# A change to a kernel

A Trainium2 kernel in Tile for eight cores. Each change is traced through the code before it is run; then its result is given, and at the end why.

## The inputs

From the reference program:

~~~python
D_MODEL = 2048
BATCH = 1
SEQ = 256
DEPTH = 2
N_MIXERS = 2
N_SSM_LAYERS = (DEPTH + 1) // 2
N_ATTN_LAYERS = DEPTH // 2
SSM_EXPAND = 2
D_INNER = SSM_EXPAND * D_MODEL
SSM_HEAD_DIM = 64
SSM_HEADS = D_INNER // SSM_HEAD_DIM
SSM_GROUPS = 8
SSM_STATE = 128
CONV_WIDTH = 4
CHUNK = 128
CONV_DIM = D_INNER + 2 * SSM_GROUPS * SSM_STATE
IN_PROJ_DIM = D_INNER + CONV_DIM + SSM_HEADS
ATTN_GROUPS = ((128, 1), (512, 4), (2048, 16))
N_ATTN_GROUPS = len(ATTN_GROUPS)
HEADS_PER_GROUP = 16
ATTN_HEAD_DIM = 64
ATTN_WIDTH = HEADS_PER_GROUP * ATTN_HEAD_DIM
QKV_DIM = 3 * N_ATTN_GROUPS * ATTN_WIDTH
D_FF = 4 * D_MODEL
EPS = 1e-5
kernel_name = "hybrid_ssd_dilated_alibi_trunk"
_drawn_inputs = setup_float32
def setup_float32(seed: int = 0) -> dict:
    key = jax.random.key(0)
    ks = jax.random.split(key, 20)
    f32 = jnp.float32
    nS, nA, L = N_SSM_LAYERS, N_ATTN_LAYERS, DEPTH
    def normal(k, shape, scale):
        return jax.random.normal(k, shape, f32) * scale
    x = jax.random.normal(ks[0], (BATCH, SEQ, D_MODEL), f32)
    norm_mix = 1.0 + normal(ks[1], (L, D_MODEL), 0.02)
    norm_mlp = 1.0 + normal(ks[2], (L, D_MODEL), 0.02)
    ssm_w_in = normal(ks[3], (nS, D_MODEL, IN_PROJ_DIM), D_MODEL ** -0.5)
    ssm_conv_w = normal(ks[4], (nS, CONV_WIDTH, CONV_DIM), CONV_WIDTH ** -0.5)
    ssm_conv_b = normal(ks[5], (nS, CONV_DIM), 0.02)
    dt0 = jnp.exp(jax.random.uniform(ks[6], (nS, SSM_HEADS), f32,
                                     math.log(1e-3), math.log(1e-1)))
    ssm_dt_bias = dt0 + jnp.log(-jnp.expm1(-dt0))
    ssm_a_log = jnp.log(jax.random.uniform(ks[7], (nS, SSM_HEADS), f32, 1.0, 16.0))
    ssm_d = 1.0 + normal(ks[8], (nS, SSM_HEADS), 0.02)
    ssm_norm_w = 1.0 + normal(ks[9], (nS, D_INNER), 0.02)
    ssm_w_out = normal(ks[10], (nS, D_INNER, D_MODEL), D_INNER ** -0.5)
    attn_w_qkv = normal(ks[11], (nA, D_MODEL, QKV_DIM), D_MODEL ** -0.5)
    attn_w_o = normal(ks[12], (nA, ATTN_WIDTH, D_MODEL), ATTN_WIDTH ** -0.5)
    mlp_w1 = normal(ks[13], (L, D_MODEL, D_FF), D_MODEL ** -0.5)
    mlp_w2 = normal(ks[14], (L, D_FF, D_MODEL), D_FF ** -0.5)
    final_norm = 1.0 + normal(ks[15], (D_MODEL,), 0.02)
    return {"x": x, "norm_mix": norm_mix, "norm_mlp": norm_mlp,
            "ssm_w_in": ssm_w_in, "ssm_conv_w": ssm_conv_w, "ssm_conv_b": ssm_conv_b,
            "ssm_dt_bias": ssm_dt_bias, "ssm_a_log": ssm_a_log, "ssm_d": ssm_d,
            "ssm_norm_w": ssm_norm_w, "ssm_w_out": ssm_w_out,
            "attn_w_qkv": attn_w_qkv, "attn_w_o": attn_w_o,
            "mlp_w1": mlp_w1, "mlp_w2": mlp_w2, "final_norm": final_norm}
def setup_float32(seed=0):
    import zlib
    import numpy as np
    out = dict(_drawn_inputs(seed))
    spreads = {}
    factors = {'norm_mlp': 2.763, 'ssm_d': 5.63, 'ssm_norm_w': 3.545, 'final_norm': 2.749}
    for name, (base, spread) in spreads.items():
        noise = np.random.default_rng([zlib.crc32(name.encode()), seed]).standard_normal(out[name].shape)
        drawn = base * np.exp(spread * noise) if base else spread * noise
        out[name] = __import__('jax').numpy.asarray(drawn.astype(out[name].dtype))
    for name, factor in factors.items():
        out[name] = (out[name] * factor).astype(out[name].dtype)
    return out
def setup_inputs():
    return {k: jnp.asarray(v).astype(jnp.bfloat16) for k, v in setup_float32(0).items()}
~~~

## The kernel

This version passes the check below. Parts that the changes do not touch are left out, as marked.

~~~python
import numpy as np
import ml_dtypes
from concourse import mybir, bass
BF = mybir.dt.bfloat16
F32 = mybir.dt.float32
I32 = mybir.dt.int32
ACT = mybir.ActivationFunctionType
ALU = mybir.AluOpType
AX = mybir.AxisListType
CORES = ("core_a", "core_b", "hbm")
EPS = 1e-5
NEG = -1e30
DEPTH = 3
def input_shard_spec():
    return {
        "ssm_w_out": (None, CORES, None),
        "attn_w_o": (None, CORES, None),
        "mlp_w1": (None, None, CORES),
        "mlp_w2": (None, CORES, None),
    }
def _consts():
    i = np.arange(128)
    ident = np.eye(128)
# ... lines 24 to 44 left out
def kernel(tc, ins, outs):
    nc = tc.nc
    PS = bass.MemoryType.PSUM
# ... lines 48 to 53 left out
    with ExitStack() as es:
        P = es.enter_context(tc.tile_pool(name="p", bufs=1))
        W = es.enter_context(tc.tile_pool(name="w", bufs=1))
        T = es.enter_context(tc.tile_pool(name="t", bufs=2))
        ACC = es.enter_context(tc.tile_pool(name="acc", bufs=6, space=PS))
        SM = es.enter_context(tc.tile_pool(name="sm", bufs=2, space=PS))
        es.enter_context(nc.allow_low_precision("bf16 kernel"))
        ET = mybir.EngineType
        es.enter_context(tc.manual_schedule(engines={ET.PE, ET.Activation, ET.DVE, ET.SP}))
        def acc(shape, dt=F32, nm="acc"):
            return ACC.tile(shape, dt, name=nm, tag="acc")
        def sm(shape, dt=F32, nm="sm"):
            return SM.tile(shape, dt, name=nm, tag="sm")
        xf = []
        for h in range(2):
            t = W.tile([128, 2048], BF, name=f"xf{h}", tag=f"w2_3_{h}")
# ... lines 70 to 72 left out
        vn = P.tile([128, 128], BF, name="vn")
        vec = P.tile([128, 128], BF, name="vec")
        nc.vector.memset(vn[:], 0.0)
        nc.vector.memset(vec[:], 0.0)
        epst = P.tile([128, 1], F32, name="epst")
# ... lines 78 to 82 left out
        cm = P.tile([128, 528], BF, name="cm")
        aq.dma_start(out=cm[:], in_=d_main[:, :])
        ident, uincl, lstrict, meanm, sel = (cm[:, 0:128], cm[:, 128:256], cm[:, 256:384], cm[:, 384:512], cm[:, 512:528])
        aq.dma_start(out=vn[0:32, :], in_=ins["norm_mix"].rearrange("l (m p) -> (l m) p", p=128))
        warm = P.tile([128, 1], F32, name="warm")
        nc.scalar.activation(warm[:], epst[:], ACT.Sqrt)
        expd = P.tile([8, 512], BF, name="expd")
        hv = P.tile([128, 16], BF, name="hv")
# ... lines 91 to 102 left out
        dsk = P.tile([8, 1], BF, name="dsk")
# ... lines 104 to 107 left out
        def wload(out, in_):
            d = nc.sync.dma_start(out=out, in_=in_)
            while gate:
                tc.add_manual_dep(d.ins, gate.pop().ins.name,
                                  mybir.DependencyInfo(mybir.DependencyClass.Sync, mybir.DependencyReason.DATA), reason="after exchange")
            if len(chain) >= DEPTH:
                tc.add_manual_dep(d.ins, chain[-DEPTH].ins.name,
                                  mybir.DependencyInfo(mybir.DependencyClass.Sync, mybir.DependencyReason.DATA), reason="queue depth")
            chain.append(d)
        def wtile(tag, shape):
            return W.tile(shape, BF, name=tag, tag=tag)
        def kview(ap):
            return ap.rearrange("(k p) c -> p k c", p=128)
        wx = []
        for q in range(4):
            t = wtile(f"s{q}", [128, 4, 512])
            wload(out=t[:], in_=kview(win[0, q * 512:(q + 1) * 512, bass.ds(pid * 512 + 4096, 512)]))
            wx.append(t)
            if q == 0:
                nc.sync.dma_start(out=xf[1][:], in_=ins["x"][0, 128:256, :])
        wdt = wtile("wdt", [128, 16, 8])
        wload(out=wdt[:], in_=kview(win[0, :, bass.ds(pid * 8 + 10240, 8)]))
        wbc = []
        for b in range(2):
            t = wtile(f"bc{b}", [128, 16, 128])
            wload(out=t[:], in_=kview(win[0, :, bass.ds(pid * 128 + 8192 + b * 1024, 128)]))
            wbc.append(t)
        xo = W.tile([32, 2048], BF, name="xo", tag="w2_2_1")
        nc.sync.dma_start(out=xo[:], in_=ins["x"][0].rearrange("(h t) f -> h t f", h=2)[:, bass.ds(pid * 16, 16), :])
        wz = []
        for q in range(4):
            t = wtile(f"s{4 + q}", [128, 4, 512])
            wload(out=t[:], in_=kview(win[0, q * 512:(q + 1) * 512, bass.ds(pid * 512, 512)]))
            wz.append(t)
        wout = []
        for n in range(4):
            t = wtile(f"wo{n}", [128, 4, 512])
            wload(out=t[:], in_=kview(ins["ssm_w_out"][0, :, n * 512:(n + 1) * 512]))
            wout.append(t)
        def load_mlp(l, w1, w2):
            for fh in range(2):
                for q in range(4):
                    t = wtile(f"w1_{fh}_{q}", [128, 4, 512])
                    w1[fh][q] = t
                    wload(out=t[:], in_=kview(ins["mlp_w1"][l, q * 512:(q + 1) * 512, fh * 512:(fh + 1) * 512]))
                    yield 1
            for n in range(4):
                for q in range(2):
                    t = wtile(f"w2_{n}_{q}", [128, 4, 512])
                    w2[n][q] = t
                    wload(out=t[:], in_=kview(ins["mlp_w2"][l, q * 512:(q + 1) * 512, n * 512:(n + 1) * 512]))
                    yield 1
        rsb = [P.tile([128, 2048], BF, name=f"rsb{h}") for h in range(2)]
        agb = [P.tile([128, 8, 256], BF, name=f"agb{h}") for h in range(2)]
        shared = [t[:] for t in rsb + agb]
        cc = es.enter_context(tc.collective(replica_groups=[list(range(8))], shared_outs=shared, sems=24))
        sems = list(cc.sems)
        def do_ag(h, src):
            s = sems.pop(0)
            inc = cc.remote_dma_broadcast_einops(agb[h][:], src[:], remote_sem=s, repeat="R p f -> S p R f")
            cc.wait_inc(s, inc, acquire=[agb[h][:]])
        def do_rs2(h, c, src, cut=1024):
            s = sems.pop(0)
            cs = slice(cut, 2048) if c else slice(0, cut)
            inc = cc.remote_dma_broadcast_einops(rsb[h][:, cs], src[:, cs], remote_sem=s, rearrange="R (S a) f -> S (R a) f")
            cc.wait_inc(s, inc, acquire=[rsb[h][:, cs]])
        def do_rs(h, src):
            s = sems.pop(0)
            inc = cc.remote_dma_broadcast_einops(rsb[h][:], src[:], remote_sem=s, rearrange="R (S a) f -> S (R a) f")
            cc.wait_inc(s, inc, acquire=[rsb[h][:]])
        def rsqrt(out, ms, scale, n, tg):
            v = T.tile([128, n], F32, name="rv", tag="rv" + tg)
            nc.scalar.activation(v[:], ms, ACT.Sqrt, scale=scale, bias=epst[:])
            nc.vector.reciprocal(out, v[:])
        def rsqrt_dve(out, ms, scale, n, tg, fill=None):
            v = T.tile([128, n], F32, name="rv", tag="rv" + tg)
            w = T.tile([128, n], F32, name="rw", tag="rw" + tg)
            nc.vector.tensor_scalar(v[:], ms, scale, EPS, op0=ALU.mult, op1=ALU.add)
            nc.vector.tensor_scalar(out.bitcast(I32), v[:].bitcast(I32), -0.5, 1597463007.0, op0=ALU.mult, op1=ALU.add)
            step = (lambda: next(fill, None)) if fill is not None else (lambda: None)
            step()
            for _ in range(2):
                nc.vector.scalar_tensor_tensor(w[:], out, -0.5, out, op0=ALU.mult, op1=ALU.mult)
                step()
                nc.vector.tensor_tensor(w[:], w[:], v[:], op=ALU.mult)
                step()
                nc.vector.scalar_tensor_tensor(out, w[:], 1.5, out, op0=ALU.add, op1=ALU.mult)
        dgx = []
        def xin(h):
            jk = T.tile([128, 2048], BF, name="jk", tag="y4", bufs=2)
            ss = T.tile([128, 4], F32, name="ss")
            for c in range(2):
                ca, cb = c * 1024, c * 1024 + 512
                nc.scalar.activation(jk[:, ca:ca + 512], xf[h][:, ca:ca + 512], ACT.Square, accum_out=ss[:, 2 * c:2 * c + 1])
                nc.vector.scalar_tensor_tensor(jk[:, cb:cb + 512], xf[h][:, cb:cb + 512], 1.0, xf[h][:, cb:cb + 512],
                                               op0=ALU.mult, op1=ALU.mult, accum_out=ss[:, 2 * c + 1:2 * c + 2])
            st = T.tile([128, 1], F32, name="st")
            nc.vector.tensor_reduce(st[:], ss[:], axis=AX.X, op=ALU.add)
            r0 = T.tile([128, 1], F32, name="r0")
            rsqrt(r0[:], st[:], 1.0 / 2048, 1, f"x{h}")
            d = T.tile([128, 128], BF, name="dgx")
            nc.vector.tensor_scalar(d[:], ident, r0[:], None, op0=ALU.mult)
            dgx.append(d)
        def preload(func):
            nc.scalar.activation(warm[:], epst[:], func)
        def xtrans(h):
            for i in range(8):
                pt = acc([128, 2, 128], nm="pt")
                for k in range(2):
                    c = i * 2 + k
                    nc.tensor.matmul(pt[:, k], lhsT=xf[h][:, c * 128:(c + 1) * 128], rhs=dgx[h][:], start=True, stop=True)
                dst = agb[h][:].rearrange("p a b -> p (a b)")[:, i * 256:(i + 1) * 256].rearrange("p (k t) -> p k t", k=2)
                if i % 2 == 0:
                    nc.vector.tensor_tensor(dst, pt[:], vt[:, i * 2:i * 2 + 2].unsqueeze(2).broadcast_to([128, 2, 128]), op=ALU.mult)
                else:
                    for k in range(2):
                        nc.scalar.activation(dst[:, k], pt[:, k], ACT.Copy, scale=vt[:, i * 2 + k:i * 2 + k + 1])
        def warmup(n):
            pw_ = sm([128, 128], F32, "pwarm")
            for _ in range(n):
                nc.tensor.matmul(pw_[:], lhsT=vec0[:], rhs=vec0[:], start=True, stop=True)
        vec0 = P.tile([128, 128], BF, name="vec0")
# ... lines 230 to 232 left out
        vt = P.tile([128, 128], F32, name="vt")
# ... lines 234 to 238 left out
        xT = P.tile([128, 2, 16, 16], F32, name="xT")
        def xown():
            px = acc([128, 16, 32], nm="px")
            for m in range(16):
                nc.tensor.matmul(px[:, m, :], lhsT=xo[:, m * 128:(m + 1) * 128], rhs=cm[0:32, 0:32], start=True, stop=True)
            for h in range(2):
                nc.vector.tensor_copy(xT[:, h], px[:, :, h * 16:(h + 1) * 16])
        NS = [None, None]
        LAST = [None, None]
        def norm1q(h):
            sq = T.tile([128, 16, 16], BF, name="sq", tag=f"sq{h}", bufs=1)
            nc.scalar.activation(sq[:], xT[:, h], ACT.Square)
            NS[h] = [sq, None]
        def norm1g(h, g0):
            gx = T.tile([128, 16, 16], F32, name="gx", tag=f"gx{h}", bufs=1)
            nc.vector.tensor_tensor(gx[:], xT[:, h], vt[:, g0:g0 + 16].unsqueeze(2).broadcast_to([128, 16, 16]), op=ALU.mult)
            NS[h][1] = gx
        def norm1s(h):
            sq, _ = NS[h]
            sqs = T.tile([128, 16], BF, name="sqs", tag=f"sqs{h}", bufs=1)
            nc.vector.tensor_reduce(sqs[:], sq[:].rearrange("p m t -> p t m"), axis=AX.X, op=ALU.add)
            NS[h][0] = sqs
        def norm2(h, f):
            sqs, gx = NS[h]
            pst = sm([128, 16], F32, "pst")
            nc.tensor.matmul(pst[:], lhsT=meanm, rhs=sqs[:], start=True, stop=True)
            r = T.tile([128, 16], F32, name="r", tag=f"r{h}")
            f(r[:], pst[:], 1.0, 16, f"n{h}")
            hm = T.tile([128, 256], BF, name="hm", tag=f"hm{h}", bufs=1)
            LAST[0] = nc.vector.tensor_tensor(hm[:].rearrange("p (m t) -> p m t", m=16), gx[:], r[:].unsqueeze(1).broadcast_to([128, 16, 16]), op=ALU.mult)
            return hm
        def hk0(h, k):
            return agb[h][:].rearrange("p a b -> p (a b)")[:, k * 128:(k + 1) * 128]
        def hk(h, k):
            return agb[h][:, :, k * 16:(k + 1) * 16]
        ngA = P.tile([128, 8], F32, name="ngA")
        dch = P.tile([128, 4], F32, name="dch")
        dgD = P.tile([128, 4, 128], BF, name="dgD")
        dgW = wtile("dgb", [128, 24, 128])
# ... lines 278 to 296 left out
        uT = P.tile([128, 6, 260], BF, name="uT")
        nc.vector.memset(uT[:, :, 0:4], 0.0)
        state = P.tile([128, 512], BF, name="state")
        def b3(ap, n, m):
            return ap.unsqueeze(2).broadcast_to([128, n, m])
        R = [{}, {}]
        def dt2(h):
# ... lines 304 to 307 left out
            d0 = T.tile([128, 8], F32, name="d0")
            nc.vector.tensor_tensor(d0[:], pdt[:], hv[:, 0:8], op=ALU.add)
            dt = r["dt"] = T.tile([128, 8], F32, name="dt")
            nc.scalar.activation(dt[:], d0[:], ACT.Softplus)
            a = T.tile([128, 8], F32, name="a")
            nc.vector.tensor_tensor(a[:], dt[:], ngA[:], op=ALU.mult)
            ah = r["ah"] = T.tile([128, 8], BF, name="ah")
            nc.vector.tensor_copy(ah[:], a[:])
            al = r["al"] = T.tile([128, 8], BF, name="al")
            nc.vector.tensor_tensor(al[:], a[:], ah[:], op=ALU.subtract)
        def dt3(h):
# ... lines 319 to 325 left out
            ec = r["ec"] = T.tile([128, 16], F32, name="ec")
            nc.scalar.activation(ec[:], pc[:], ACT.Exp)
            aU = r["aU"] = T.tile([128, 2, 8, 128], BF, name="aU", tag="y4", bufs=2)
# ... lines 329 to 331 left out
        def dt4(h):
            r = R[h]
            LT = r["LT"] = T.tile([128, 8, 128], BF, name="LT", tag="b2", bufs=5)
            for g in range(2):
                pl = acc([128, 4, 128], nm="pl")
                for v in range(2):
                    nc.tensor.matmul(pl[:], lhsT=lstrict, rhs=r["aU"][:, v, g * 4:(g + 1) * 4, :], start=v == 0, stop=v == 1)
                nc.scalar.activation(LT[:, g * 4:(g + 1) * 4], pl[:], ACT.Exp)
        def s1x(h):
            o = 4 + h * 128
            pxx = acc([128, 4, 128], nm="pxx")
            for k in range(16):
                for m in range(4):
                    nc.tensor.matmul(pxx[:, m], lhsT=wx[k // 4][:, k % 4, m * 128:(m + 1) * 128], rhs=hk0(h, k),
                                     start=(k == 0 and m == 0), stop=k == 15, skip_group_check=True)
                    yield 1
            nc.scalar.activation(uT[:, 0:4, o:o + 128], pxx[:], ACT.Copy)
        def s1bc(h):
            o = 4 + h * 128
            pbc = acc([128, 2, 128], nm="pbc")
            for b in range(2):
                for k in range(16):
                    nc.tensor.matmul(pbc[:, b], lhsT=wbc[b][:, k, :], rhs=hk0(h, k),
                                     start=(k == 0 and b == 0), stop=k == 15, skip_group_check=True)
                    yield 1
            nc.vector.tensor_copy(uT[:, 4:6, o:o + 128], pbc[:])
        def s1z(h):
            r = R[h]
            pz = acc([128, 4, 128], nm="pz")
            for k in range(16):
                for m in range(4):
                    nc.tensor.matmul(pz[:, m], lhsT=wz[k // 4][:, k % 4, m * 128:(m + 1) * 128], rhs=hk0(h, k),
                                     start=(k == 0 and m == 0), stop=k == 15, skip_group_check=True)
                    yield 1
            zs = r["zs"] = T.tile([128, 4, 128], BF, name="zs", tag="b1", bufs=6)
            nc.scalar.activation(zs[:], pz[:], ACT.Silu)
        def conv(h):
            o = 4 + h * 128
            xs = R[h]["xs"] = T.tile([128, 6, 128], BF, name="xs")
            for g, ms in enumerate(((4, 5), (0, 1, 2, 3))):
                pcv = acc([128, 4, 128], nm="pcv")
                for i, m in enumerate(ms):
                    for t in range(4):
                        nc.tensor.matmul(pcv[:, i], lhsT=dgW[:, t * 6 + m, :], rhs=uT[:, m, o - 3 + t:o + 125 + t],
                                         start=t == 0, stop=t == 3)
                for i, m in enumerate(ms):
                    nc.scalar.activation(xs[:, m], pcv[:, i], ACT.Silu, bias=vt[:, 104 + m:105 + m])
        def ssd1(h):
# ... lines 380 to 383 left out
            cbm = T.tile([128, 128], BF, name="cbm")
            nc.vector.tensor_tensor(cbm[:], pcb[:], uincl, op=ALU.mult)
            M = r["M"] = T.tile([128, 8, 128], BF, name="M", tag="b2", bufs=5)
# ... lines 387 to 390 left out
            if h == 0:
                nc.tensor.transpose(pxt[:, 4], xs[:, 4], ident)
                btk = r["btk"] = T.tile([128, 128], BF, name="btk", tag="b1", bufs=6)
                nc.scalar.copy(btk[:], pxt[:, 4])
            xdt = r["xdt"] = T.tile([128, 512], BF, name="xdt", tag="b1", bufs=6)
            nc.vector.tensor_tensor(xdt[:].rearrange("p (j d) -> p j d", j=8), pxt[:, 0:4].rearrange("p m (j d) -> p (m j) d", d=64),
                                    b3(dt[:], 8, 64), op=ALU.mult)
        def ssd2(h):
            r = R[h]
            xs, ec, M, xdt = r["xs"], r["ec"], r["M"], r["xdt"]
            py = acc([128, 512], nm="py")
            for m in range(4):
                nc.tensor.matmul(py[:, m * 128:(m + 1) * 128], lhsT=xs[:, m], rhs=dgD[:, m, :], start=m == 0, stop=False, skip_group_check=True)
            for j in range(8):
                nc.tensor.matmul(py[:, j * 64:(j + 1) * 64], lhsT=M[:, j, :], rhs=xdt[:, j * 64:(j + 1) * 64], start=False, stop=True, skip_group_check=True)
            ygb = r["ygb"] = T.tile([128, 512], BF, name="ygb", tag="b1", bufs=6)
            if h == 0:
                nc.vector.tensor_copy(ygb[:], py[:])
            else:
                po = acc([128, 512], nm="poff")
                nc.tensor.matmul(po[:], lhsT=xs[:, 5], rhs=state[:], start=True, stop=True)
                t1 = T.tile([128, 512], F32, name="t1", tag="f3", bufs=2)
                nc.vector.tensor_tensor(t1[:].rearrange("p (j d) -> p j d", j=8), po[:].rearrange("p (j d) -> p j d", j=8),
                                        b3(ec[:, 0:8], 8, 64), op=ALU.mult)
                nc.vector.tensor_tensor(ygb[:], t1[:], py[:], op=ALU.add)
        def ssd_state1(h):
            r = R[h]
            xdd = r["xdd"] = T.tile([128, 512], BF, name="xdd", tag="b1", bufs=6)
            nc.vector.tensor_tensor(xdd[:].rearrange("p (j d) -> p j d", j=8), r["xdt"][:].rearrange("p (j d) -> p j d", j=8),
                                    b3(r["ec"][:, 8:16], 8, 64), op=ALU.mult)
        def ssd_state2(h):
            r = R[h]
            pst = acc([128, 512], nm="pstt")
            nc.tensor.matmul(pst[:], lhsT=r["btk"][:], rhs=r["xdd"][:], start=True, stop=True)
            nc.scalar.copy(state[:], pst[:])
        def ssd3(h):
            for _ in ssd3_gen(h):
                pass
        def ssd3_gen(h):
            r = R[h]
            pyt = sm([128, 4, 128], BF, "pyt")
            for m in range(4):
                nc.tensor.transpose(pyt[:, m], r["ygb"][:, m * 128:(m + 1) * 128], ident)
            yT = r["yT"] = T.tile([128, 4, 128], BF, name="yT", tag="b1", bufs=6)
            for m in range(4):
                nc.vector.scalar_tensor_tensor(yT[:, m], pyt[:, m], vt[:, 110 + m:111 + m], r["zs"][:, m], op0=ALU.mult, op1=ALU.mult)
                if m % 2:
                    yield
            yg = T.tile([128, 4, 128], F32, name="yg", tag="f3", bufs=2)
            nc.vector.tensor_tensor(yg[:], pyt[:], r["zs"][:], op=ALU.mult)
            ysq = r["ysq"] = T.tile([128, 4, 128], BF, name="ysq", tag="b1", bufs=6)
            nc.scalar.activation(ysq[:], yg[:], ACT.Square)
        def ystat(h):
            r = R[h]
            pss = sm([128, 1], F32, "pss")
            for m in range(4):
                nc.tensor.matmul(pss[:], lhsT=r["ysq"][:, m], rhs=meanm[:, 0:1], start=m == 0, stop=m == 3)
            ry = r["ry"] = T.tile([128, 1], F32, name="ry")
            (rsqrt if h else rsqrt_dve)(ry[:], pss[:], 4.0, 1, f"y{h}")
        def lastblock(lhs, rhs, nk, dst, scale=None):
            for c in range(2):
                pw = acc([128, 256], nm="pw")
                for k in range(nk):
                    nc.tensor.matmul(pw[:], lhsT=lhs(k), rhs=rhs(k, slice(c * 256, (c + 1) * 256)), start=k == 0, stop=k == nk - 1)
                    yield 2
                evac(c, dst[:, c * 256:(c + 1) * 256], pw[:], scale() if scale else None)
        def evac(n, dst, src, scale=None):
            if n % 2:
                if scale is None:
                    i = nc.vector.tensor_copy(dst, src)
                else:
                    i = nc.vector.tensor_scalar(dst, src, scale, None, op0=ALU.mult)
            else:
                if scale is None:
                    i = nc.scalar.copy(dst, src)
                else:
                    i = nc.scalar.activation(dst, src, ACT.Copy, scale=scale)
            LAST[n % 2] = i
        def outp(h):
            r = R[h]
            ys = T.tile([128, 2048], BF, name="ys", tag="y4", bufs=2)
            pws = []
            for n in range(3):
                pw = acc([128, 512], nm="pw")
                for k in range(4):
                    nc.tensor.matmul(pw[:], lhsT=r["yT"][:, k], rhs=wout[n][:, k, :], start=k == 0, stop=k == 3)
                    yield 4
                pws.append(pw)
                if n == 2 * h:
                    ystat(h)
                if n == 1 + h:
                    for i in range(2):
                        evac(i, ys[:, i * 512:(i + 1) * 512], pws[i][:], r["ry"][:])
                    do_rs2(h, 0, ys)
                if n == 2:
                    evac(n, ys[:, n * 512:(n + 1) * 512], pw[:], r["ry"][:])
            yield from lastblock(lambda k: r["yT"][:, k], lambda k, cs: wout[3][:, k, cs], 4, ys[:, 1536:2048], lambda: r["ry"][:])
            do_rs2(h, 1, ys)
        def fold(h):
            pf = acc([128, 16, 16], nm="pf")
            for m in range(16):
                nc.tensor.matmul(pf[:, m], lhsT=rsb[h][:, m * 128:(m + 1) * 128], rhs=sel, start=True, stop=True)
            nc.vector.tensor_tensor(xT[:, h], xT[:, h], pf[:], op=ALU.add)
        def step1(h, g0):
            fold(h)
            norm1q(h)
            norm1g(h, g0)
            norm1s(h)
        def step2(h, f=None):
            do_ag(h, norm2(h, f or rsqrt))
        def mlp1(h, w1):
            aT = R[h]["aT"] = T.tile([128, 8, 128], BF, name="aT", tag="b2", bufs=5)
            for fh in range(2):
                pa = acc([128, 4, 128], nm="pa")
                for k in range(16):
                    for f in range(4):
                        nc.tensor.matmul(pa[:, f], lhsT=w1[fh][k // 4][:, k % 4, f * 128:(f + 1) * 128], rhs=hk(h, k),
                                         start=(k == 0 and f == 0), stop=k == 15, skip_group_check=True)
                        yield 1
                rl = T.tile([128, 4, 128], F32, name="rl", tag="f3", bufs=2)
                nc.scalar.activation(rl[:], pa[:], ACT.Relu)
                nc.vector.tensor_tensor(aT[:, fh * 4:(fh + 1) * 4], rl[:], rl[:], op=ALU.mult)
        def mlp2(h, w2, last=False):
            aT = R[h]["aT"]
            ys = T.tile([128, 2048], BF, name="ys", tag="y4", bufs=2)
            pws = [acc([128, 512], nm="pw") for _ in range(2)]
            for f in range(8):
                for n in range(2):
                    nc.tensor.matmul(pws[n][:], lhsT=aT[:, f], rhs=w2[n][f // 4][:, f % 4, :], start=f == 0, stop=f == 7)
                    yield 4
            for n in range(2):
                evac(n, ys[:, n * 512:(n + 1) * 512], pws[n][:])
            pw = acc([128, 512], nm="pw")
            for f in range(8):
                nc.tensor.matmul(pw[:], lhsT=aT[:, f], rhs=w2[2][f // 4][:, f % 4, :], start=f == 0, stop=f == 7)
                yield 4
            evac(2, ys[:, 1024:1536], pw[:])
            if last:
                do_rs2(h, 0, ys, 1536)
            yield from lastblock(lambda f: aT[:, f], lambda f, cs: w2[3][f // 4][:, f % 4, cs], 8, ys[:, 1536:2048])
            if last:
                do_rs2(h, 1, ys, 1536)
            else:
                do_rs(h, ys)
        kT = P.tile([128, 3, 256], BF, name="kT")
        vk = P.tile([128, 2, 3, 128], BF, name="vk")
        qp = [[P.tile([128, 3, 128], BF, name=f"qp{h}{e}") for e in range(2)] for h in range(2)]
        for h in range(2):
            nc.gpsimd.memset(qp[h][0][64:128], 0.0)
            nc.gpsimd.memset(qp[h][1][0:64], 0.0)
        w1a, w2a, w1b, w2b = ([[None] * 4 for _ in range(n)] for n in (2, 4, 2, 4))
        def prep_bias():
            for e in range(2):
                for g in range(3):
                    nc.vector.scalar_tensor_tensor(LD["bias"][:, e, g], LD["ca"][:, 0], slp[:, e * 3 + g:e * 3 + g + 1], LD["ca"][:, 1 + g], op0=ALU.mult, op1=ALU.add)
        AS = [{}, {}]
        def qkv_qk(h):
            for t in range(2):
                pq = acc([128, 3, 128], nm="pq")
                for g in range(3):
                    for k in range(16):
                        nc.tensor.matmul(pq[:, g], lhsT=wq[t * 3 + g][:, k, :], rhs=hk(h, k), start=k == 0, stop=k == 15)
                        yield 1
                if t == 0:
                    for e in range(2):
                        sl = slice(e * 64, e * 64 + 64)
                        if e == 0:
                            nc.scalar.activation(qp[h][e][sl], pq[sl], ACT.Copy, scale=0.125)
                        else:
                            nc.vector.tensor_scalar(qp[h][e][sl], pq[sl], 0.125, None, op0=ALU.mult)
                else:
                    nc.vector.tensor_copy(kT[:, :, h * 128:(h + 1) * 128], pq[:])
        def qkv_v(h):
            pv_ = acc([128, 3, 128], nm="pvv")
            for g in range(3):
                for k in range(16):
                    nc.tensor.matmul(pv_[:, g], lhsT=wq[6 + g][:, k, :], rhs=hk(h, k), start=k == 0, stop=k == 15)
                    yield 1
            vT = AS[h]["vT"] = T.tile([128, 3, 128], BF, name="vT", tag="b2", bufs=5)
            (nc.vector.tensor_copy if h else nc.scalar.copy)(vT[:], pv_[:])
        def vtrans(h):
            pvt = sm([128, 3, 128], BF, "pvt")
            for g in range(3):
                nc.tensor.transpose(pvt[:, g], AS[h]["vT"][:, g], ident)
            nc.scalar.copy(vk[:, h], pvt[:])
        def score(h, e):
            for _ in score_gen(h, e):
                pass
        def score_gen(h, e):
            nk = 128 * (h + 1)
            sb = T.tile([128, 3, nk], F32, name="sb", tag="f3", bufs=2)
            mx = T.tile([128, 3], F32, name="mx")
            pscs = []
            ptile = [acc([128, 2, nk], nm="psc"), acc([128, 1, nk], nm="psc")]
            for g in range(3):
                psc = ptile[g // 2][:, g % 2]
                nc.tensor.matmul(psc, lhsT=qp[h][e][:, g], rhs=kT[:, g, 0:nk], start=True, stop=True)
                pscs.append(psc)
            for g in range(3):
                nc.vector.tensor_tensor_reduce(sb[:, g], pscs[g], LD["bias"][:, e, g, 256 - nk:256], scale=1.0, scalar=3.0 * NEG,
                                               op0=ALU.add, op1=ALU.max, accum_out=mx[:, g:g + 1])
                yield
            nm = T.tile([128, 1], F32, name="nm")
            nc.vector.tensor_reduce(nm[:], mx[:], axis=AX.X, op=ALU.max, negate=True)
            yield
            pe = T.tile([128, 3, nk], BF, name="pe", tag="b2", bufs=5)
            den = T.tile([128, 1], F32, name="den")
            nc.scalar.activation(pe[:], sb[:], ACT.Exp, bias=nm[:], accum_out=den[:])
            AS[h][e] = pe, den
        def ptrans(h, e):
            pe, rd = AS[h][e]
            nb = 3 * (h + 1)
            ppt = acc([128, nb, 128], BF, nm="ppt")
            pef = pe[:].rearrange("p g k -> p (g k)")
            for b in range(nb):
                nc.tensor.transpose(ppt[:, b], pef[:, b * 128:(b + 1) * 128], ident)
            pT = T.tile([128, nb, 128], BF, name="pT", tag="b2", bufs=5)
            evac(e, pT[:], ppt[:])
            AS[h][e] = pT, rd
        def pval(h):
            nb = 3 * (h + 1)
            osb = AS[h]["o"] = T.tile([128, 128], BF, name="osb")
            for e in range(2):
                pT, den = AS[h][e]
                rd = T.tile([128, 1], F32, name="rd")
                nc.vector.reciprocal(rd[:], den[:])
                pov = sm([128, 64], F32, "pov")
                for b in range(nb):
                    g, kb = divmod(b, h + 1)
                    nc.tensor.matmul(pov[:], lhsT=pT[:, b], rhs=vk[:, kb, g, e * 64:(e + 1) * 64],
                                     start=b == 0, stop=b == nb - 1)
                nc.vector.tensor_scalar(osb[:, e * 64:(e + 1) * 64], pov[:], rd[:], None, op0=ALU.mult)
        def otrans(h):
            pot = sm([128, 128], BF, "pot")
            nc.tensor.transpose(pot[:], AS[h]["o"][:], ident)
            oT = AS[h]["oT"] = T.tile([128, 128], BF, name="oT")
            nc.vector.tensor_copy(oT[:], pot[:])
        def wop(h):
            ys = T.tile([128, 2048], BF, name="ys", tag="y4", bufs=2)
            for n in range(3):
                pw = acc([128, 512], nm="pw")
                nc.tensor.matmul(pw[:], lhsT=AS[h]["oT"][:], rhs=LD["wo"][:, n, :], start=True, stop=True)
                evac(n, ys[:, n * 512:(n + 1) * 512], pw[:])
            for _ in lastblock(lambda k: AS[h]["oT"][:], lambda k, cs: LD["wo"][:, 3, cs], 1, ys[:, 1536:2048]):
                pass
            do_rs(h, ys)
        FN = [{}, {}]
        def fin_fold(h, c):
            f = FN[h]
            if c == 0:
                f["sq"] = T.tile([128, 16, 16], BF, name="sq", tag=f"sq{h}", bufs=1)
                f["gx"] = T.tile([128, 16, 16], BF, name="gxb", tag=f"hm{h}", bufs=1)
                f["ft"] = T.tile([16, 2048], BF, name="ft", tag="y4", bufs=2)
                f["pst"] = sm([16, 1], F32, "pst")
                f["pft"] = []
            m0, m1 = (12, 16) if c else (0, 12)
            n = m1 - m0
            pf = acc([128, n, 16], nm="pf")
            for i in range(n):
                m = m0 + i
                nc.tensor.matmul(pf[:, i], lhsT=rsb[h][:, m * 128:(m + 1) * 128], rhs=sel, start=True, stop=True)
            nc.vector.tensor_tensor(xT[:, h, m0:m1], xT[:, h, m0:m1], pf[:], op=ALU.add)
            nc.scalar.activation(f["sq"][:, m0:m1], xT[:, h, m0:m1], ACT.Square)
            nc.vector.tensor_tensor(f["gx"][:, m0:m1], xT[:, h, m0:m1], vt[:, 64 + m0:64 + m1].unsqueeze(2).broadcast_to([128, n, 16]), op=ALU.mult)
        def fin_stat(h, c):
            f = FN[h]
            for m in range(*((12, 16) if c else (0, 12))):
                nc.tensor.matmul(f["pst"][:], lhsT=f["sq"][:, m], rhs=meanm[:, 0:1], start=m == 0, stop=m == 15)
            if c:
                v = T.tile([16, 1], F32, name="fv")
                nc.scalar.activation(v[:], f["pst"][:], ACT.Sqrt, bias=epst[0:16])
                r = f["r"] = T.tile([16, 1], F32, name="fr")
                nc.vector.reciprocal(r[:], v[:])
        def fin_trans(h, g):
            f = FN[h]
            pft = acc([16, 4, 128], nm="pft")
            for i in range(4):
                nc.tensor.matmul(pft[:, i], lhsT=f["gx"][:, g * 4 + i], rhs=ident, start=True, stop=True)
            f["pft"].append(pft)
        def fin_out(h):
            f = FN[h]
            fin = agb[h][:].rearrange("p a b -> p (a b)")
            for g in range(4):
                evac(g, f["ft"][:, g * 512:(g + 1) * 512], f["pft"][g][:].rearrange("p a b -> p (a b)"), f["r"][:])
                if g:
                    cs = slice(0 if g == 1 else g * 512, (g + 1) * 512)
                    s = sems.pop(0)
                    inc = cc.remote_dma_broadcast_einops(fin[:, cs], f["ft"][:, cs], remote_sem=s, repeat="R p f -> S (R p) f")
                    cc.wait_inc(s, inc, acquire=[fin[:, cs]])
                    nc.sync.dma_start(out=outs[0][0, h * 128:(h + 1) * 128, cs], in_=fin[:, cs])
        wq = []
        slp = P.tile([128, 6], F32, name="slp")
        LD = {}
        def load_attn():
            ca = LD["ca"] = T.tile([128, 4, 256], BF, name="ca", tag="b2", bufs=5)
            wload(out=ca[:], in_=d_attn[:, :].rearrange("p (a b) -> p a b", a=4))
            nc.sync.dma_start(out=slp[:], in_=d_slope[bass.ds(pid, 1), :].broadcast_to([128, 6]))
            LD["bias"] = W.tile([128, 2, 3, 256], F32, name="bias", tag="dgb")
            qd = ins["attn_w_qkv"]
            QT = [f"s{i}" for i in range(8)] + ["wq8"]
            for b in range(9):
                t = wtile(QT[b], [128, 16, 128])
                wq.append(t)
                for q in range(2):
                    wload(out=t[:, q * 8:(q + 1) * 8], in_=kview(qd[0, q * 1024:(q + 1) * 1024, bass.ds(pid * 128 + b * 1024, 128)]))
                    yield 1
            LD["wo"] = wtile("wo0", [128, 4, 512])
            wload(out=LD["wo"][:], in_=ins["attn_w_o"][0].rearrange("p (n c) -> p n c", n=4))
            yield 1
        def gl(g, n=None):
            gate.extend([i for i in LAST if i is not None])
            run(g, n)
        def run(g, n=None):
            c = 0
            for u in g:
                c += u or 0
                if n is not None and c >= n:
                    return
        def chain_gens(*gs):
            for g in gs:
                yield from g
        xa, bca, za = s1x(0), s1bc(0), s1z(0)
        xb, bcb, zb = s1x(1), s1bc(1), s1z(1)
# ... lines 714 to 781 left out
        lb = load_mlp(1, w1b, w2b)
# ... lines 783 to 793 left out
        step2(1)
        gl(lb, 5)
        run(qa)
        run(va, 10)
# ... lines 798 to 810 left out
        wop(0)
        gl(lb, 2)
        run(qb)
        preload(ACT.Sqrt)
        run(vb, 4)
        step1(0, 48)
# ... lines 817 to 819 left out
        score(1, 0)
        gl(lb, 4)
        run(vb, 12)
        score(1, 1)
        run(vb)
        ma, mb = chain_gens(mlp1(0, w1b), mlp2(0, w2b, True)), chain_gens(mlp1(1, w1b), mlp2(1, w2b, True))
        run(ma, 20)
        vtrans(1)
        ptrans(1, 0)
        run(ma, 12)
        ptrans(1, 1)
        run(ma, 12)
        pval(1)
        run(ma, 8)
        otrans(1)
        run(ma, 8)
        wop(1)
        gl(lb)
        run(ma, 46)
        step1(1, 48)
        run(ma, 26)
        step2(1)
        run(ma)
        run(mb, 50)
        fin_fold(0, 0)
        fin_fold(0, 1)
        run(mb, 20)
        for g in range(4):
            fin_trans(0, g)
        fin_stat(0, 0)
        fin_stat(0, 1)
        fin_out(0)
        run(mb)
        fin_fold(1, 0)
        for g in range(3):
            fin_trans(1, g)
        fin_stat(1, 0)
        fin_fold(1, 1)
        fin_stat(1, 1)
        fin_trans(1, 3)
        fin_out(1)
~~~

## The check

Each version is built for the chip and then run in the instruction-level simulator with its race detector on. The run must end, and the outputs must be finite and agree with the reference within bounds. A version can fail by a data race, a semaphore race, a deadlock, NaN or inf, wrong values, a read of memory that it has not written, or a refusal by the build. The simulator fills memory that was never written with NaN and refuses most reads of bytes that still belong to an earlier tile. Tile gives a tile its slot at its first write; tiles of one tag take their slots in the order in which the code first writes them, while other ready work may be reordered; a deadlock over slots is found when the kernel is built. The race detector takes semaphore waits and drains, with what follows from them, as order. Queue order serves between TensorE's matmuls and transposes, except in the row-tile case below; on another engine it does not order a compute instruction's write after an earlier compute instruction's read, whatever the distance. It also counts as data races, when nothing orders them, two engines on one PSUM bank and 32-partition quadrant, reads included; two matmuls from different row tiles of one tiling mode into one bank and quadrant; and two Pool instructions in which different Q7 cores both read or both write the same 16 partitions, the cores being counted from each operand's start partition. A wait on an engine's compute instruction covers its earlier compute instructions. Most reads of SBUF or PSUM bytes last written under another tensor's name are refused, padding included.

## Change 1, to the kernel above

~~~diff
--- before.py
+++ after.py
@@ -166,11 +166,13 @@
             s = sems.pop(0)
             inc = cc.remote_dma_broadcast_einops(agb[h][:], src[:], remote_sem=s, repeat="R p f -> S p R f")
             cc.wait_inc(s, inc, acquire=[agb[h][:]])
-        def do_rs2(h, c, src, cut=1024):
+        def do_rsp(h, c0, c1, src):
             s = sems.pop(0)
-            cs = slice(cut, 2048) if c else slice(0, cut)
+            cs = slice(c0, c1)
             inc = cc.remote_dma_broadcast_einops(rsb[h][:, cs], src[:, cs], remote_sem=s, rearrange="R (S a) f -> S (R a) f")
             cc.wait_inc(s, inc, acquire=[rsb[h][:, cs]])
+        def do_rs2(h, c, src):
+            do_rsp(h, c * 1024, (c + 1) * 1024, src)
         def do_rs(h, src):
             s = sems.pop(0)
             inc = cc.remote_dma_broadcast_einops(rsb[h][:], src[:], remote_sem=s, rearrange="R (S a) f -> S (R a) f")
@@ -447,13 +449,15 @@
                 nc.tensor.matmul(pss[:], lhsT=r["ysq"][:, m], rhs=meanm[:, 0:1], start=m == 0, stop=m == 3)
             ry = r["ry"] = T.tile([128, 1], F32, name="ry")
             (rsqrt if h else rsqrt_dve)(ry[:], pss[:], 4.0, 1, f"y{h}")
-        def lastblock(lhs, rhs, nk, dst, scale=None):
-            for c in range(2):
-                pw = acc([128, 256], nm="pw")
+        def lastblock(lhs, rhs, nk, dst, scale=None, cuts=(0, 256, 512)):
+            for c in range(len(cuts) - 1):
+                cs = slice(cuts[c], cuts[c + 1])
+                n = cuts[c + 1] - cuts[c]
+                pw = acc([128, n], nm="pw")
                 for k in range(nk):
-                    nc.tensor.matmul(pw[:], lhsT=lhs(k), rhs=rhs(k, slice(c * 256, (c + 1) * 256)), start=k == 0, stop=k == nk - 1)
-                    yield 2
-                evac(c, dst[:, c * 256:(c + 1) * 256], pw[:], scale() if scale else None)
+                    nc.tensor.matmul(pw[:], lhsT=lhs(k), rhs=rhs(k, cs), start=k == 0, stop=k == nk - 1)
+                    yield n // 128
+                evac(c, dst[:, cs], pw[:], scale() if scale else None)
         def evac(n, dst, src, scale=None):
             if n % 2:
                 if scale is None:
@@ -520,17 +524,23 @@
                     yield 4
             for n in range(2):
                 evac(n, ys[:, n * 512:(n + 1) * 512], pws[n][:])
+            if last:
+                do_rsp(h, 0, 1024, ys)
             pw = acc([128, 512], nm="pw")
             for f in range(8):
                 nc.tensor.matmul(pw[:], lhsT=aT[:, f], rhs=w2[2][f // 4][:, f % 4, :], start=f == 0, stop=f == 7)
                 yield 4
             evac(2, ys[:, 1024:1536], pw[:])
+            lhs, rhs = lambda f: aT[:, f], lambda f, cs: w2[3][f // 4][:, f % 4, cs]
             if last:
-                do_rs2(h, 0, ys, 1536)
-            yield from lastblock(lambda f: aT[:, f], lambda f, cs: w2[3][f // 4][:, f % 4, cs], 8, ys[:, 1536:2048])
-            if last:
-                do_rs2(h, 1, ys, 1536)
+                lb = lastblock(lhs, rhs, 8, ys[:, 1536:2048], cuts=(0, 256, 384, 512))
+                for i, u in enumerate(lb):
+                    if i == 8:
+                        do_rsp(h, 1024, 1792, ys)
+                    yield u
+                do_rsp(h, 1792, 2048, ys)
             else:
+                yield from lastblock(lhs, rhs, 8, ys[:, 1536:2048])
                 do_rs(h, ys)
         kT = P.tile([128, 3, 256], BF, name="kT")
         vk = P.tile([128, 2, 3, 128], BF, name="vk")
@@ -635,15 +645,15 @@
                 pass
             do_rs(h, ys)
         FN = [{}, {}]
-        def fin_fold(h, c):
+        zt = P.tile([128, 8 * 272], BF, name="zt")
+        ztv = zt[:].rearrange("p (g c) -> p g c", c=272)[:, :, 0:256].rearrange("p g (i c) -> p g i c", c=128)[:, :, :, 0:16]
+        nc.gpsimd.memset(zt[:], 0.0)
+        def fin_fold(h, m0, m1):
             f = FN[h]
-            if c == 0:
+            if m0 == 0:
                 f["sq"] = T.tile([128, 16, 16], BF, name="sq", tag=f"sq{h}", bufs=1)
-                f["gx"] = T.tile([128, 16, 16], BF, name="gxb", tag=f"hm{h}", bufs=1)
-                f["ft"] = T.tile([16, 2048], BF, name="ft", tag="y4", bufs=2)
-                f["pst"] = sm([16, 1], F32, "pst")
-                f["pft"] = []
-            m0, m1 = (12, 16) if c else (0, 12)
+                f["pst"] = sm([128, 1], F32, "pst")
+                f["pft"] = [acc([128, 128], nm="pft") for _ in range(2)]
             n = m1 - m0
             pf = acc([128, n, 16], nm="pf")
             for i in range(n):
@@ -651,33 +661,35 @@
                 nc.tensor.matmul(pf[:, i], lhsT=rsb[h][:, m * 128:(m + 1) * 128], rhs=sel, start=True, stop=True)
             nc.vector.tensor_tensor(xT[:, h, m0:m1], xT[:, h, m0:m1], pf[:], op=ALU.add)
             nc.scalar.activation(f["sq"][:, m0:m1], xT[:, h, m0:m1], ACT.Square)
-            nc.vector.tensor_tensor(f["gx"][:, m0:m1], xT[:, h, m0:m1], vt[:, 64 + m0:64 + m1].unsqueeze(2).broadcast_to([128, n, 16]), op=ALU.mult)
-        def fin_stat(h, c):
+            g2 = lambda ap: ap.rearrange("p (g i) t -> p g i t", i=2)
+            nc.vector.tensor_tensor(ztv[:, m0 // 2:m1 // 2], g2(xT[:, h, m0:m1]),
+                                    g2(vt[:, 64 + m0:64 + m1].unsqueeze(2).broadcast_to([128, n, 16])), op=ALU.mult)
+        def fin_stat(h, m0, m1):
             f = FN[h]
-            for m in range(*((12, 16) if c else (0, 12))):
-                nc.tensor.matmul(f["pst"][:], lhsT=f["sq"][:, m], rhs=meanm[:, 0:1], start=m == 0, stop=m == 15)
-            if c:
-                v = T.tile([16, 1], F32, name="fv")
-                nc.scalar.activation(v[:], f["pst"][:], ACT.Sqrt, bias=epst[0:16])
-                r = f["r"] = T.tile([16, 1], F32, name="fr")
+            for m in range(m0, m1):
+                nc.tensor.matmul(f["pst"][:], lhsT=f["sq"][:, m].unsqueeze(1).broadcast_to([128, 8, 16]), rhs=meanm[:, 0:1],
+                                 start=m == 0, stop=m == 15)
+            if m1 == 16:
+                v = T.tile([128, 1], F32, name="fv")
+                nc.scalar.activation(v[:], f["pst"][:], ACT.Sqrt, bias=epst[:])
+                r = f["r"] = T.tile([128, 1], F32, name="fr")
                 nc.vector.reciprocal(r[:], v[:])
-        def fin_trans(h, g):
+        def fin_trans(h, m0, m1):
             f = FN[h]
-            pft = acc([16, 4, 128], nm="pft")
-            for i in range(4):
-                nc.tensor.matmul(pft[:, i], lhsT=f["gx"][:, g * 4 + i], rhs=ident, start=True, stop=True)
-            f["pft"].append(pft)
+            for m in range(m0, m1):
+                nc.tensor.matmul(f["pft"][m % 2][:], lhsT=zt[:, m * 128 + (m // 2) * 16:][:, 0:128], rhs=ident, start=m < 2, stop=m >= 14)
         def fin_out(h):
             f = FN[h]
-            fin = agb[h][:].rearrange("p a b -> p (a b)")
-            for g in range(4):
-                evac(g, f["ft"][:, g * 512:(g + 1) * 512], f["pft"][g][:].rearrange("p a b -> p (a b)"), f["r"][:])
-                if g:
-                    cs = slice(0 if g == 1 else g * 512, (g + 1) * 512)
-                    s = sems.pop(0)
-                    inc = cc.remote_dma_broadcast_einops(fin[:, cs], f["ft"][:, cs], remote_sem=s, repeat="R p f -> S (R p) f")
-                    cc.wait_inc(s, inc, acquire=[fin[:, cs]])
-                    nc.sync.dma_start(out=outs[0][0, h * 128:(h + 1) * 128, cs], in_=fin[:, cs])
+            ft = T.tile([128, 256], BF, name="ft", tag=f"hm{h}", bufs=1)
+            for i in range(2):
+                evac(i, ft[:, i * 128:(i + 1) * 128], f["pft"][i][:], f["r"][:])
+            ov = outs[0][0, h * 128:(h + 1) * 128].rearrange("(R t) (g c) -> g t R c", t=16, c=256)
+            for j in range(2):
+                ps = slice(j * 64, (j + 1) * 64)
+                s = sems.pop(0)
+                inc = cc.remote_dma_broadcast_einops(agb[h][ps], ft[ps], remote_sem=s, repeat="R p f -> S p R f")
+                cc.wait_inc(s, inc, acquire=[agb[h][ps]])
+                nc.sync.dma_start(out=ov[j * 4:(j + 1) * 4], in_=agb[h][ps].rearrange("(g t) R c -> g t R c", t=16))
         wq = []
         slp = P.tile([128, 6], F32, name="slp")
         LD = {}
@@ -841,20 +853,14 @@
         step2(1)
         run(ma)
         run(mb, 50)
-        fin_fold(0, 0)
-        fin_fold(0, 1)
+        fin_fold(0, 0, 16)
         run(mb, 20)
-        for g in range(4):
-            fin_trans(0, g)
-        fin_stat(0, 0)
-        fin_stat(0, 1)
+        fin_trans(0, 0, 16)
+        fin_stat(0, 0, 16)
         fin_out(0)
         run(mb)
-        fin_fold(1, 0)
-        for g in range(3):
-            fin_trans(1, g)
-        fin_stat(1, 0)
-        fin_fold(1, 1)
-        fin_stat(1, 1)
-        fin_trans(1, 3)
+        for m0, m1 in ((0, 8), (8, 14), (14, 16)):
+            fin_fold(1, m0, m1)
+            fin_stat(1, m0, m1)
+            fin_trans(1, m0, m1)
         fin_out(1)
~~~

### Trace

1. Hunks in order.
 - `do_rsp(h, c0, c1, src)`: any column range of `rsb[h]`, one semaphore per call. `do_rs2` becomes a wrapper without `cut`.
 - `lastblock`: gains `cuts`; the `acc` tile is `[128, n]`; it yields `n // 128`.
 - `mlp2`, last layer: sends columns 0:1024, 1024:1792 and 1792:2048 instead of 0:1536 and 1536:2048.
 - New `zt` in pool P, [128, 2176] BF, Pool memset; strided view `ztv`.
 - `fin_fold`: ranges of m; `gx` and the old `ft` go; `pst` is [128,1]; two `pft` tiles [128,128]; scaled x goes into `ztv`.
 - `fin_stat`: stationary operand broadcast over 8, all 128 partitions.
 - `fin_trans`: accumulating matmuls from windows of `zt`.
 - `fin_out`: `ft` [128,256] under tag `hm{h}`, two broadcasts of 64 partitions into `agb[h]`, two output DMAs.
 - The call sites follow.

2. Semaphores: does `sems.pop(0)` run out of 24? Two `outp` calls use 4, `wop` 2, layer-0 `mlp2` 2. The gathers use 6 if each of three norms per half has one; some of those calls are left out. The last `mlp2` goes from 2 to 3 per half (4 to 6 in all), and `fin_out` from 3 to 2 per half (6 to 4). The sum is 24 before and after, and each call pops its own.

3. `lastblock` with cuts (0, 256, 384, 512): n = 256, 128, 128, with yields of 2, 1, 1. In `mlp2`, i = 0..7 are the matmuls of c = 0. Reaching i = 8 requires resuming past `evac(0, dst[:, 0:256])`, so `ys[:, 1536:1792]` is written when `do_rsp(h, 1024, 1792, ys)` is traced. Columns 1024:1536 come from `evac(2, ...)` before the loop. Exhaustion runs the last evac before `do_rsp(h, 1792, 2048, ys)`. Columns 0:1024 are evacuated by n = 0, 1 before the first send. Every sent byte has a writer.

4. Receiving side: `fin_fold(1, 0, 8)` reads `rsb[1][:, 0:1024]`, (8, 14) reads 1024:1792, (14, 16) reads 1792:2048. These match the three `acquire` ranges exactly. For h = 0, `fin_fold(0, 0, 16)` follows `run(ma)`, which traced all three sends.

5. PSUM. `pft` tiles are requested in `fin_fold` but take slots at their first write in `fin_trans`. For h = 0: mb at 50 holds a `pa`, `pf` comes and goes, mb reaches 70 with its second `pa` (fh = 1), then two `pft`. That is at most four live of six. For h = 1: two `pft` live while `pf` turns over, three at most. `pst` is one SM slot. `pf` [128,16,16] F32 is 1 KiB and `pft` is 512 B, each within a bank. No slot cycle appears.

6. `fin_stat`: column q*16+t of the stationary operand is `sq[:, m, t]`, so `pst[q*16+t]` is token t's mean square over 16 matmuls with `start` at m = 0 and `stop` at 15. Sqrt over 128 rows with `epst[:]` is legal. The [128,1] scale then suits rows ordered g*16+t.

7. `ztv` by hand: group g starts at column 272g; within its first 256 columns i selects 128i; columns 0:16 remain. Block m = 2g+i therefore lies at 272g + 128i, width 16. Examples: m = 0 at 0, m = 1 at 128, m = 2 at 272, m = 7 at 944, m = 15 at 7*272+128 = 2032. The last ends at 2048, inside 2176. The input is `xT[:, h, m0:m1]` regrouped in pairs, with even bounds 0, 8, 14, 16, so shapes agree.

8. Does the window in `fin_trans` put block m on output rows 16g..16g+15, as `fin_out` needs? The line is `lhsT=zt[:, m * 128 + (m // 2) * 16:][:, 0:128]`.
 - Start for m = 2g+i: 256g + 128i + 16g = 272g + 128i.
 - m = 0: window 0:128, block at offset 0.
 - m = 2: window 272:400, block at 272, offset 0; rows 16..31 were needed.
 - m = 7: window 944:1072, block at 944, offset 0; rows 48..63 were needed.
 - m = 15: window 2032:2160, block at 2032, offset 0; rows 112..127 were needed.
 A window starting at m*128 would hold the block at offset 16g; the added `(m // 2) * 16` cancels exactly that shift. The next block starts at least 128 columns later, so columns 16..127 of every window are memset zeros.

9. Consequence: out = lhsT.T @ ident, so rows 0..15 of `pft[m % 2]` receive block m and rows 16..127 receive 0. With `start=m < 2` and stop only at m = 14 and 15, eight matmuls per tile accumulate. The TensorE page of the Trainium skill gives the product as `lhsT.T @ rhs`, and its PSUM page says later matmuls add where the bit is set. Rows 0..15 end as the sum over g of eight feature blocks; the rest is zero. `fin_out` scales this by `r` and sends it, and `ov` maps g to output columns 256g. Columns 0:256 of every token hold sums of eight features and the remaining 1792 columns are 0. All values are finite. The reference has normally spread values scaled by `final_norm` near 2.75, so the mismatch is gross on every schedule.

10. Uninitialised data: the memset covers all of `zt`, the DVE rewrites blocks, and windows end at 2160 < 2176. No NaN. The second half overwrites the same blocks after `fin_trans(0)` has read them; Tile tracks that pair.

11. Output DMA: `agb[h][ps].rearrange("(g t) R c -> g t R c", t=16)` gives the SBUF side a non-leading dim t stepping whole partitions. The DMA page of the Trainium skill warns that such a pattern builds, runs and mis-addresses on the chip. Whether the builder refuses it or the simulator reads it flat is not shown. It may add a second wrong-value source.

12. Space: `zt` adds 4352 B.
 - W: 31 tags of 4096 + 256 + 6144 = 133376.
 - P, visible: about 33.3 KB.
 - T: y4 8192, b2 10240, b1 6144, f3 6144, sq/gx/hm 4096, xs 3072, four small bf16 pairs 2048, and about 2 KB of small tiles, near 42 KB.
 With `zt` the sum is about 213 000, against about 212,800. This is at the edge within a few hundred bytes. A refusal is possible, not established.

13. Weighing: step 8 is certain on every schedule and gives finite wrong numbers. Steps 11 and 12 are possible faults; a space refusal would be met earlier but is not established. The forecast is that the run ends with outputs that are mostly zero and disagree with the reference.

Verdict before the run: it gives wrong values (chance of passing: 3 in 100).

### Result

The version was refused by the build.

~~~text
AssertionError: matmul: the stationary operand (lhsT) lowers to [[256, 128], [0, 8], [1, 16]], which must be a [K, M] pattern with exactly one free dimension (got 3 dims including the partition dim); slice or rearrange lhsT so its free dims merge (the compiler back end: "RHS AP can only have one free dimension")
~~~

## Trying a fix

The message lists the stationary operand as [[256, 128], [0, 8], [1, 16]]: 128 partitions with row step 256, the eightfold repeat from `broadcast_to([128, 8, 16])`, then 16 tokens of `f["sq"][:, m]`. Steps 0 and 1 cannot merge, so two free dims reach `lhsT`, where one is allowed. The new matmul in `fin_stat` is the fault; no other printed `lhsT` repeats. A repair can store the 128 columns. Summing each range over m first keeps that copy at 256 bytes, in tag `hm{h}`. Behind it wait step 8 (the block must keep offset 16g, so the window starts at m * 128), step 11 (one output DMA per 16 partitions removes the split partition dim) and step 12 (`zt` takes tag `dgb`, free once `bias` is read).

~~~diff
--- before.py
+++ after.py
@@ -646,7 +646,4 @@
             do_rs(h, ys)
         FN = [{}, {}]
-        zt = P.tile([128, 8 * 272], BF, name="zt")
-        ztv = zt[:].rearrange("p (g c) -> p g c", c=272)[:, :, 0:256].rearrange("p g (i c) -> p g i c", c=128)[:, :, :, 0:16]
-        nc.gpsimd.memset(zt[:], 0.0)
         def fin_fold(h, m0, m1):
             f = FN[h]
@@ -667,7 +664,10 @@
         def fin_stat(h, m0, m1):
             f = FN[h]
-            for m in range(m0, m1):
-                nc.tensor.matmul(f["pst"][:], lhsT=f["sq"][:, m].unsqueeze(1).broadcast_to([128, 8, 16]), rhs=meanm[:, 0:1],
-                                 start=m == 0, stop=m == 15)
+            sqs = T.tile([128, 16], BF, name="sqs", tag=f"sqs{h}", bufs=1)
+            nc.vector.tensor_reduce(sqs[:], f["sq"][:, m0:m1].rearrange("p m t -> p t m"), axis=AX.X, op=ALU.add)
+            sq8 = T.tile([128, 8, 16], BF, name="sq8", tag=f"hm{h}", bufs=1)
+            nc.vector.tensor_copy(sq8[:], sqs[:].unsqueeze(1).broadcast_to([128, 8, 16]))
+            nc.tensor.matmul(f["pst"][:], lhsT=sq8[:].rearrange("p q t -> p (q t)"), rhs=meanm[:, 0:1],
+                             start=m0 == 0, stop=m1 == 16)
             if m1 == 16:
                 v = T.tile([128, 1], F32, name="fv")
@@ -678,5 +678,5 @@
             f = FN[h]
             for m in range(m0, m1):
-                nc.tensor.matmul(f["pft"][m % 2][:], lhsT=zt[:, m * 128 + (m // 2) * 16:][:, 0:128], rhs=ident, start=m < 2, stop=m >= 14)
+                nc.tensor.matmul(f["pft"][m % 2][:], lhsT=zt[:, m * 128:(m + 1) * 128], rhs=ident, start=m < 2, stop=m >= 14)
         def fin_out(h):
             f = FN[h]
@@ -690,5 +690,6 @@
                 inc = cc.remote_dma_broadcast_einops(agb[h][ps], ft[ps], remote_sem=s, repeat="R p f -> S p R f")
                 cc.wait_inc(s, inc, acquire=[agb[h][ps]])
-                nc.sync.dma_start(out=ov[j * 4:(j + 1) * 4], in_=agb[h][ps].rearrange("(g t) R c -> g t R c", t=16))
+                for g in range(j * 4, (j + 1) * 4):
+                    nc.sync.dma_start(out=ov[g], in_=agb[h][g * 16:(g + 1) * 16])
         wq = []
         slp = P.tile([128, 6], F32, name="slp")
@@ -854,4 +855,7 @@
         run(ma)
         run(mb, 50)
+        zt = W.tile([128, 8 * 272], BF, name="zt", tag="dgb")
+        ztv = zt[:].rearrange("p (g c) -> p g c", c=272)[:, :, 0:256].rearrange("p g (i c) -> p g i c", c=128)[:, :, :, 0:16]
+        nc.gpsimd.memset(zt[:], 0.0)
         fin_fold(0, 0, 16)
         run(mb, 20)
~~~

`sq8` merges to one free dim of 128, and each window of `zt` holds one block at offset 16g. Semaphores stay at 24. `zt` needs 4352 of the 6144 bytes of `dgb`, so it adds no space. The rounded bf16 sum repeats what `norm1s` does. Risks are the single slots of `sqs1` and `hm1` over three ranges, which free in order, and the broadcasts of 64 partitions, which nothing printed has tried. A pass is more likely than not. Chance of passing: 72 in 100.

The patched version passed the check.

The run confirms that the patched version builds and passes; it was not run on a chip. The patch cures the refusal, for the check. Its other hunks were not tested alone: step 8's window is wrong by arithmetic, step 11's effect in the check is unproven, and moving `zt` for step 12 rests on an approximate sum. Given up: unrounded sums over m, an early memset, and 4 output DMAs, now 16.

## Why change 1 failed

Two free dims of more than one element each merge only when the outer step equals the inner step times the inner count, here 1 × 16 = 16; the repeat with step 0 fails that. The limit of one free dimension on `lhsT` comes from the build's message. Before the change `fin_stat` passed `f["sq"][:, m]`, a single run of 16 elements, and was within it. No program was built, so nothing reached a chip.

On a chip. The build refuses this version, so no program exists and nothing reaches a chip.

The trace in hindsight. Step 6 went wrong. It worked out what "column q*16+t of the stationary operand" holds and went on with "Sqrt over 128 rows with `epst[:]` is legal". It tested the activation and took the new `lhsT` as legal. The printed kernel gave a hint: `hk` passes a pattern with two free dims as `rhs`, while every printed `lhsT` of the passing kernel has one.

Step 13 consequently ranked wrong values first, although a build refusal is met earlier. The only refusal that it weighed was one over space.

Step 8 holds: its misplaced window is a separate fault by arithmetic, not run because the build stopped. The patched version starts the window at 128m = 256g + 128i while the block stays at 272g + 128i, so the offset is 16g, matching the rows that `ov` expects. Steps 11 and 12 stay open as predictions: no run had the partition-splitting view or the 4352 B in pool P without the refused operand, and the patched version has neither.

To carry over. When a change gives a matmul a broadcast or rearranged stationary operand, write out its [step, count] pairs and check that the free dims merge into one. A step-0 repeat in front of a run of more than one element does not merge, so the copies have to be written to memory first, or the matmul has to be arranged so that `lhsT` needs no repeat.
